# A change to a kernel

A Trainium2 kernel in raw Bass for eight cores. Each change is traced through the code before it is run; then its result is given, and at the end why.

## The inputs

From the reference program:

~~~python
D_MODEL = 1024
BATCH = 32
SEQ = 256
DEPTH = 1
DEC_BATCH = 4
DEC_SEQ = 2048
PAST_LEN = 256
GRID_W = 64
D_MIX = D_MODEL
M_HEADS = 4
M_HEAD_DIM = 128
M_WIDTH = M_HEADS * M_HEAD_DIM
M_CHUNK = 64
A_HEADS = 8
A_NOPE = 64
A_ROPE = 32
A_QK = A_NOPE + A_ROPE
A_VDIM = 64
A_WIDTH = A_HEADS * A_VDIM
Q_LORA = 384
KV_LORA = 256
ROPE_BASE = 10000.0
D_FF = 4 * D_MODEL
EPS = 1e-6
Q_BLOCK = 128
IN_SIZES = (M_WIDTH, M_WIDTH, M_WIDTH, M_WIDTH, 4 * M_HEADS, Q_LORA, KV_LORA, A_ROPE)
N_IN = 4 * M_WIDTH + 4 * M_HEADS + Q_LORA + KV_LORA + A_ROPE
def setup_inputs(seed: int = 0) -> dict:
    key = jax.random.key(seed)
    ks = jax.random.split(key, 32)
    f32 = jnp.float32
    def nrm(k, shape, s):
        return s * jax.random.normal(k, shape, f32)
    L = DEPTH
    i_bias = nrm(ks[20], (L, 2, 1, M_HEADS), 0.1)
    f_bias = jnp.linspace(3.0, 6.0, M_HEADS, dtype=f32) + nrm(ks[21], (L, 2, 1, M_HEADS), 0.1)
    return {
        "x_prompt": nrm(ks[0], (BATCH, SEQ, D_MODEL), 1.0),
        "x_sample": nrm(ks[1], (DEC_BATCH, DEC_SEQ, D_MODEL), 1.0),
        "cache_mla_ckv": nrm(ks[2], (DEC_BATCH, L, PAST_LEN, KV_LORA), 1.0),
        "cache_mla_krope": nrm(ks[3], (DEC_BATCH, L, PAST_LEN, A_ROPE), 1.0),
        "state_mlstm_C": nrm(ks[4], (DEC_BATCH, L, 2, M_HEADS, M_HEAD_DIM, M_HEAD_DIM), 0.05),
        "state_mlstm_n": nrm(ks[5], (DEC_BATCH, L, 2, M_HEADS, M_HEAD_DIM), 0.5),
        "state_mlstm_m": jax.random.uniform(ks[6], (DEC_BATCH, L, 2, M_HEADS), f32, -1.0, 2.0),
        "c": nrm(ks[7], (DEC_BATCH, D_MODEL), 1.0),
        "c_ctx": nrm(ks[8], (D_MODEL,), 1.0),
        "norm1_g": 1.0 + nrm(ks[9], (L, D_MODEL), 0.02),
        "norm2_g": 1.0 + nrm(ks[10], (L, D_MODEL), 0.02),
        "w_ada": nrm(ks[11], (L, D_MODEL, 6 * D_MODEL), 0.5 * D_MODEL ** -0.5),
        "b_ada": nrm(ks[12], (L, 6 * D_MODEL), 0.02),
        "w_in": nrm(ks[13], (L, D_MODEL, N_IN), D_MODEL ** -0.5),
        "mlstm_gate_b": jnp.concatenate([i_bias, f_bias], axis=2).reshape(L, 4 * M_HEADS),
        "mlstm_norm_g": 1.0 + nrm(ks[14], (L, M_WIDTH), 0.02),
        "q_lora_g": 1.0 + nrm(ks[15], (L, Q_LORA), 0.02),
        "kv_lora_g": 1.0 + nrm(ks[16], (L, KV_LORA), 0.02),
        "w_q_up": nrm(ks[17], (L, Q_LORA, A_HEADS * A_QK), Q_LORA ** -0.5),
        "w_kv_up": nrm(ks[18], (L, KV_LORA, A_HEADS * (A_NOPE + A_VDIM)), KV_LORA ** -0.5),
        "q_head_g": 1.0 + nrm(ks[19], (L, A_QK), 0.02),
        "k_head_g": 1.0 + nrm(ks[22], (L, A_QK), 0.02),
        "w_out": nrm(ks[23], (L, D_MIX, D_MODEL), D_MIX ** -0.5),
        "w_mlp_up": nrm(ks[24], (L, D_MODEL, D_FF), D_MODEL ** -0.5),
        "w_mlp_down": nrm(ks[25], (L, D_FF, D_MODEL), D_FF ** -0.5),
    }
~~~

## The kernel

This version passes the check below. Parts that the changes do not touch are left out, as marked.

~~~python
import numpy as np
from contextlib import ExitStack
import concourse.bass as bass
import concourse.mybir as mybir
from concourse.bass_utils import run_bass_kernel_spmd
F32 = mybir.dt.float32
BF16 = mybir.dt.bfloat16
AF = mybir.ActivationFunctionType
ALU = mybir.AluOpType
AX = mybir.AxisListType
EPS = 1e-6
NEG = -30000.0
# ... lines 13 to 19 left out
    def of(self, *name):
        return self.sem, self.at.get(name, 0)
# ... lines 22 to 26 left out
    def wait_ge(self, sem, value):
        if value > self.seen.get(id(sem), 0):
            self.eng.wait_ge(sem, value)
            self.seen[id(sem)] = value
class Ring:
    def __init__(self, tiles, where):
        self.tiles, self.where, self.k = tiles, where, 0
        self.freed = [None] * len(tiles)
    def take(self, name, sig, *event):
        i = self.k % len(self.tiles)
        self.k += 1
        before = self.freed[i]
        self.freed[i] = (sig, event)
        self.where[name] = self.tiles[i]
        return self.tiles[i], (before[0].of(*before[1]) if before else (None, 0))
# ... lines 42 to 45 left out
        ring.freed = self.freed[i:i + 1]
# ... lines 47 to 62 left out
def emit(nc, tables):
# ... lines 64 to 106 left out
    at_pe, at_act, at_dve, at_pool = signal("at_pe"), signal("at_act"), signal("at_dve"), signal("at_pool")
    ml_pe, ml_act, ml_dve, ml_pool = signal("ml_pe"), signal("ml_act"), signal("ml_dve"), signal("ml_pool")
# ... lines 109 to 160 left out
    def plan(sfx, isS):
        J = Box()
        J.s, J.isS = sfx, isS
        J.cond = 1 if isS else 0
        J.xin, J.yout = (xs, ys) if isS else (xp, yp)
        J.NT = 16 if isS else 8
        J.NK = 18 if isS else 8
# ... lines 168 to 172 left out
        J.hmaT = N("hmaT", [128, 8, 1024], BF16)
        keep = B.at
        J.qT = N("qT", [128, 4, 1024], BF16)
        J.ktok = N("ktok", [128, J.NT, 512], BF16)
        J.v1 = N("v1", [128, J.NT, 4, 130], BF16)
        J.motok = N("motok", [128, 8, 512], BF16)
        J.R = 96 if isS else 64
        J.G = N("G", [128, 2, J.R], F32)
        J.MX = N("MX", [128, 128], BF16)
        J.ML = N("ML", [128, 128], BF16)
        J.GX = N("GX", [128, 128], BF16)
        J.GL = N("GL", [128, 128], BF16)
        J.WX = N("WX", [128, 128], BF16)
        J.TS = N("TS", [128, 3, J.R], F32)
        J.mb = N("mb", [1, 104], F32)
        mix = B.at
        J.qlnT = N("qlnT", [128, 3, 1024], BF16)
        ckv_at = B.at
        J.ckvT = N("ckvT", [128, 2, J.NK * 128], BF16)
        J.kr = N("kr", [128, J.NK, 32], F32)
        lat = B.at
        if not isS:
            B.at = jobs[0].wu_at
        J.xt = two("xt", [128, 1024], F32)
        J.xnb = two("xnb", [128, 1024], BF16, 4)
        if not isS:
            assert lat <= jobs[0].wu_at and B.at <= jobs[0].wu_at + 16384
            B.at = jobs[0].wu_at + 16384
        J.ssb = ssb
        hT_at = B.at
        J.hTg = two("hTg", [128, 8, 512], BF16)
        J.mof = two("mof", [128, 512], F32)
        J.latf = two("latf", [128, 672], F32)
        J.lss = two("lss", [128, 2], F32)
        J.qlnb = two("qlnb", [128, 384], BF16)
        J.ckvf = two("ckvf", [128, 256], F32)
        J.ckvb = two("ckvb", [128, 256], BF16)
        if isS:
            J.ctxb = N("ctxb", [128, 2, 256], BF16)
        in_end = B.at
        J.wi = N("wi", [128, 8, 2736], BF16, True)
        assert B.at <= B.end - 8 * 2736 * 2
        if isS:
            B.at = hT_at
            J.wab = two("waba", [128, 8, 512], BF16, 4)
            assert B.at <= B.end - 8 * 2736 * 2
        B.at = lat
        J.KT = N("KT", [128, 8, J.NK * 128], BF16)
        if isS:
            J.QT = N("QT", [128, 8, 1024], BF16)
        J.V = N("V", [128, J.NK, 4, 192], BF16)
        if not isS:
            J.QT = N("QT", [128, 8, 1024], BF16)
            B.at = max(B.at, in_end)
        wgb_at = B.at
        J.Tq = N("Tq", [128, 8, 64], F32)
        J.sqk = two("sqk", [128, 8, 64], F32)
        J.qn = two("qn", [128, 8, 96], BF16)
        J.krb = N("krb", [128, J.NK, 32], BF16)
        J.onesr = N("onesr", [128, 128], F32)
        J.A = N("A", [128, 128], F32)
        J.gr = N("gr", [128, 128], F32)
        J.Mr = N("Mr", [128, 128], F32)
        J.Wr = N("Wr", [64, 128], F32)
        J.wr = N("wr", [128, 128], F32)
        J.flr = N("flr", [64, 128], F32)
        J.rem = two("rem", [64, 128], F32)
        J.mid = two("mid", [64, 128], BF16)
        J.lastc = N("lastc", [128, 2], F32)
        J.mcol = N("mcol", [128, 4], F32)
        J.dg = N("dg", [128, 128], F32)
        J.endrow = N("endrow", [1, 256], F32)
        J.mt = N("mt", [1, 32], F32)
        skr_at = B.at
        J.skr = N("skr", [128, J.NK], F32)
        J.ssk = N("ssk", [128, J.NK, 8], F32)
        J.ssq = two("ssq", [128, 8], F32)
        end = B.at
        B.at = base
        J.wq = N("wq", [128, 3, 768], BF16)
        J.wkv = N("wkv", [128, 2, 1024], BF16)
        J.sqq = N("sqq", [128, 8, 96], F32)
        J.cs = N("cs", [128, 16, 64], F32)
        assert B.at <= base + 16384
        B.at = junk_at
        J.rt = two("rt", [128, 8, 32], F32)
        B.at = ckv_at if isS else end
        J.Eb = two("Eb", [128, 1024], BF16, 3)
        J.rcpb = N("rcpb", [128, 1024], F32)
        if isS:
            B.at = wgb_at
            J.wgb = two("wabb", [128, 8, 512], BF16)
            assert B.at <= skr_at
        B.at = base
        J.ocp = N("ocp", [128, 1024], F32)
# ... lines 268 to 274 stand in the diff
        NCH = len(J.chains)
        J.Cst = two("Cst", [128, 4, 129], F32, 2)
        if not isS:
            at = B.at
            B.at = jobs[0].out_end
            J.Cst = J.Cst + [N("Cst%d" % ci, [128, 4, 129], F32) for ci in range(2, NCH)]
            assert B.at <= B.end - 16384
            B.at = at
        J.Cd = two("Cd", [128, 4, 129], F32, NCH)
        J.Cbs = two("Cbs", [128, 4, 129], BF16, NCH)
        J.kT = N("kT", [128, 4, 1024], BF16)
        J.hsum = N("hsum", [128, 8, 512], F32)
        J.Dm = two("Dm", [128, 512], F32)
        J.Pm = two("Pm", [128, 512], BF16)
        J.qs = two("qs", [128, 512], BF16)
        J.kw = two("kw", [128, 512], BF16)
        J.dn = two("dn", [128, 8], F32)
        J.mg = two("mg", [128, 512], F32)
        J.sqh = N("sqh", [128, 512], F32)
        J.hs = two("hs", [128, 4], F32)
        J.hmtok = two("hmtok", [128, 512], BF16)
        J.wo = N("wo", [128, 8, 1024], BF16, True)
        assert B.at <= B.end - 16384
        J.row_of = {}
        for d, s, tiles, full in J.chains:
            for i, tile in enumerate(tiles):
                if isS:
                    J.row_of[(d, tile)] = (32 + 4 * i) if not d else (4 * (i - 8) if full[i] else 64 + 4 * i)
                else:
                    J.row_of[(d, tile)] = 32 * (1 - d) + 16 * i + 4 * s
        J.blocks = [(0, True, 32), (32, False, 68), (64, True, 0)] if isS else [(0, True, 0), (32, False, 48)]
        J.units, at, done, place = [], {}, set(), [0] * NCH
        for u, ci in enumerate(turns):
            d, s, tiles, full = J.chains[ci]
            x = Box()
            x.u, x.ci, x.d, x.i = u, ci, d, place[ci]
            x.tile, x.full = tiles[x.i], full[x.i]
            x.row = J.row_of[(d, x.tile)]
            x.state = isS or x.i > 0
            x.feeds = x.i + 1 < len(tiles) and full[x.i + 1]
            x.next = J.row_of[(d, tiles[x.i + 1])] if x.i + 1 < len(tiles) else None
            x.prev = at.get(ci, -1)
            x.first = x.full and x.tile not in done
            x.last = x.full and x.tile in done
            if x.full:
                done.add(x.tile)
            at[ci] = u
            place[ci] += 1
            J.units.append(x)
        J.last_of = at
        J.fulls = [x.u for x in J.units if x.full]
        J.ends = [x.u for x in J.units if x.last]
        for x in J.units:
            x.f = J.fulls.index(x.u) if x.full else None
            x.e = J.ends.index(x.u) if x.last else None
        J.order = [J.units[u].tile for u in J.ends]
        B.at = keep
        J.xmid = N("xmid", [128, 8, 1024], F32)
        J.h2T = N("h2T", [128, 8, 1024], BF16)
        J.wu_at = B.at
        J.wu = two("wu", [128, 8, 1024], BF16)
        J.wd = two("wd", [128, 8, 1024], BF16)
        J.rl = two("rl", [128, 512], BF16)
        J.tmpy = two("tmpy", [128, 1024], F32)
        assert not isS or B.at <= B.end - 8 * 2736 * 2
        J.tmpx = two("tmpx", [128, 1024], F32)
        J.ssc = two("ssc", [128, 4], F32)
        J.xnc = two("xnc", [128, 1024], BF16, 4)
        J.out_end = B.at
        assert B.at <= B.end - 16384
        B.at = base
        J.ub = two("ub", [128, 8, 512], BF16)
        return J
    jobs.append(plan("S", True))
    jobs.append(plan("P", False))
    rope_v = rope_cs.rearrange("(j p) d -> p j d", p=128)
    wi_v = w_in.rearrange("(c p) n -> p c n", p=128)
    wa_v = w_ada.rearrange("(c p) n -> p c n", p=128)
    wu_v = w_up.rearrange("(c p) n -> p c n", p=128)
    wd_v = w_dn.rearrange("(f p) n -> p f n", p=128)
# ... lines 355 to 446 left out
    def by_act(J, h):
        return h == 7 if J.isS else h not in (1, 4)
# ... lines 449 to 453 left out
    def tensor_program(q):
        rings = [Ring(t, where) for t in ps_p]
        q.wait_ge(*ada_dve.of("scT", 1))
        for b in range(4):
            ps, freed = rings[2].take(("ada", b), ada_dve, "ada", b)
# ... lines 459 to 461 left out
        for ji, J in enumerate(jobs):
# ... lines 463 to 466 left out
    def tensor_in(q, J, big, trs, sml):
        pe, j = nc.tensor, J.s
        def turn(g, half):
            for k in (2 * half, 2 * half + 1):
                pt, freed = trs.take((j, "hT", g, k), in_dve, j, "hT", g, 2 * k + 1)
# ... lines 472 to 478 left out
        def query(g):
            hT = J.hTg[g % 2]
            for h in range(4):
                ps, freed = sml.take((j, "q", g, h), in_act, j, "q", g, h)
# ... lines 483 to 490 left out
        def keys_values(ti):
            hT, ts = tokens(ti)
            pb, freed = big.take((j, "kv", ti), in_act, j, "v", ti)
# ... lines 494 to 500 left out
        def output_gate(ti):
            hT, ts = tokens(ti)
            pb, freed = big.take((j, "mo", ti), in_act, j, "mo", ti)
# ... lines 504 to 508 left out
        def lowrank(ti):
            hT, ts = tokens(ti)
            pb, freed = big.take((j, "lat", ti), in_dve, j, "latf", ti)
# ... lines 512 to 531 left out
    def tensor_latent(q, J, trs, ti):
        pe, j = nc.tensor, J.s
        if is_own(ti):
            pt, freed = trs.take((j, "qln", ti), in_act, j, "qlnT", ti)
# ... lines 536 to 540 left out
        pt, freed = trs.take((j, "ckv", ti), in_act, j, "ckvT", ti)
        q.wait_ge(*freed)
        if ti < J.NT:
            q.wait_ge(*in_pool.of(j, "ckvb", ti))
            src = J.ckvb[ti % 2][:]
        else:
            q.wait_ge(*l_ctx.of(j))
            src = J.ctxb[:, ti - J.NT, :]
        for c in range(2):
            mm = pe.transpose(pt[:, c * 128:(c + 1) * 128], src[:, c * 128:(c + 1) * 128], identb[:])
        mm.then_inc(*in_pe(j, "ckv", ti))
    def tensor_attend(q, J, big, trs, sml):
# ... lines 553 to 557 left out
        for what, i in prep_order(J):
            if what == "latent":
                tensor_latent(q, J, trs, i)
            elif what == "kv":
                pb, freed = big.take((j, "akv", i), at_act, j, "v", i)
# ... lines 563 to 568 left out
            elif what == "kf":
                p, b = i
                k0, k1 = key_blocks(J)[b]
                q.wait_ge(*in_act.of(j, "ckvT", k1 // 128 - 1))
                ps, freed = sml.take((j, "kf", i), at_act if (p + b) % 2 else at_dve, j, "kf", i)
                q.wait_ge(*freed)
                for c in range(2):
                    mm = pe.matmul(ps[:, 0:k1 - k0], lhsT=J.wkv[:, c, p * 128:(p + 1) * 128], rhs=J.ckvT[:, c, k0:k1], start=c == 0, stop=c == 1)
                mm.then_inc(*at_pe(j, "kf", i))
            elif what == "q":
                pb, freed = big.take((j, "aq", i), at_dve, j, "r1", i)
                q.wait_ge(*freed)
                q.wait_ge(*in_act.of(j, "qlnT", i))
                for nb in range(2):
                    for c in range(3):
                        mm = pe.matmul(pb[:, nb * 512:nb * 512 + 384], lhsT=J.qlnT[:, c, i * 128:(i + 1) * 128], rhs=J.wq[:, c, nb * 384:(nb + 1) * 384], start=c == 0, stop=c == 2)
                mm.then_inc(*at_pe(j, "aq", i))
            elif what == "kr":
                t0, t1 = kr_blocks(J)[i]
                pt, freed = trs.take((j, "krT", i), at_act, j, "krT", i)
                q.wait_ge(*freed)
                q.wait_ge(*at_pool.of(j, "krb"))
                for t in range(t0, t1):
                    mm = pe.transpose(pt[0:32, (t - t0) * 128:(t - t0 + 1) * 128], J.krb[:, t, :], identb[:])
                mm.then_inc(*at_pe(j, "krT", i))
            elif what == "rows on TensorE":
                if i == 0:
                    q.wait_ge(*rows_free)
                tensor_rows(q, J, i)
            elif what == "qT":
                pt, freed = trs.take((j, "qT", i), at_act, j, "qT", i)
                q.wait_ge(*freed)
                q.wait_ge(*at_dve.of(j, "nope", i))
                q.wait_ge(*at_pool.of(j, "rope", i))
                for h in range(8):
                    mm = pe.transpose(pt[0:96, h * 128:(h + 1) * 128], J.qn[i % 2][:, h, :], identb[:])
                mm.then_inc(*at_pe(j, "qT", i))
        tensor_heads(q, J)
    def tensor_heads(q, J):
        pe, j = nc.tensor, J.s
        items = [(h, i) for h in range(8) for i in range(len(head_items(J)))]
        if J.isS:
            st, po, px = Ring(ps_h[0][0:2], where), Ring(ps_h[0][2:3], where), Ring(ps_h[2], where)
        else:
            st, po = Ring(ps_a[0][0:2], where), Ring(ps_a[0][2:4], where)
        def modulation(n):
            b, t = (n - MOD_FROM) // MOD_ITEMS, (n - MOD_FROM) % MOD_ITEMS
            if not 0 <= b < 8:
                return
            w = J.wgb[b % 2]
            if t == 0:
                q.wait_ge(*l_wab[b % 2].of(b))
            k, c = (t // 8, t % 8) if b in GATES else (0, t)
            if c == 0:
                _, freed = px.take(("ada2", b, k), ada_dve, "ada2", b, k)
                q.wait_ge(*freed)
            ps = where[("ada2", b, k)]
            if b in GATES:
                mm = pe.matmul(ps[:, :], lhsT=scT[:, c, k:k + 1].to_broadcast([128, 128]), rhs=w[:, c, :], start=c == 0, stop=c == 7)
            else:
                f = t // 4
                for c in (t % 4 * 2, t % 4 * 2 + 1):
                    mm = pe.matmul(ps[:, 2 * f:2 * f + 2], lhsT=w[:, c, f * 128:(f + 1) * 128], rhs=scT[:, c, :], start=c == 0, stop=c == 7)
            if t % 8 == 7 if b in GATES else t == 15:
                mm.then_inc(*ada_pe("ada2", b, k))
        def scores(n):
            h, i = items[n]
            ps, freed = st.take((j, "st", n), at_act, j, "E", n)
            q.wait_ge(*freed)
            for kt, q0, col, w in head_items(J)[i]:
                mm = pe.matmul(ps[:, col:col + w], lhsT=J.KT[0:96, h, kt * 128:(kt + 1) * 128], rhs=J.QT[0:96, h, q0:q0 + w], start=True, stop=True)
            mm.then_inc(*at_pe(j, "st", n))
        q.wait_ge(*l_rep.of(j))
        q.wait_ge(*at_act.of(j, "qT", 7))
        q.wait_ge(*at_act.of(j, "rk"))
        q.wait_ge(*at_pool.of(j, "one"))
        q.wait_ge(*ml_dve.of(j, "TS"))
        q.wait_ge(*at_dve.of(j, "kf", (3, len(key_blocks(J)) - 1)))
        q.wait_ge(*at_dve.of(j, "r1", 7))
        scores(0)
# ... lines 649 to 655 stand in the diff
            if n + 2 < len(items):
                scores(n + 2)
            E = J.Eb[n % 3]
            for kt, q0, col, w in head_items(J)[i]:
                fst = kt == 0 if J.isS else kt % 2 == 0
                lst = kt == 17 if J.isS else kt % 2 == 1
                if J.isS and i == 0:
                    q.wait_ge(*at_dve.of(j, "ocp", h - 1, q0))
                mm = pe.matmul(o[:, q0:q0 + w], lhsT=values(J, kt, h), rhs=E[:, col:col + w], start=fst, stop=lst)
            mm.then_inc(*at_pe(j, "pv", n))
            if J.isS:
                modulation(n)
    def tensor_rows(q, J, k):
        pe, j, R, ps = nc.tensor, J.s, J.R, ps_r
        if k == 0:
            q.wait_ge(*ml_act.of(j, "lf"))
            pe.transpose(ps[0:R, 0:128], J.G[:, 0, :], identf[:])
            pe.transpose(ps[0:R, 128:256], J.G[:, 1, :], identf[:]).then_inc(*ml_pe(j, "gates"))
        elif k == 1:
            q.wait_ge(*ml_dve.of(j, "lastc"))
            for i in range(2):
                mm = pe.transpose(ps[0:1, 256 + i * 128:256 + i * 128 + R], J.lastc[0:R, i:i + 1], identf[0:R, 0:R])
            mm.then_inc(*ml_pe(j, "ends"))
        elif k == 2:
            q.wait_ge(*ml_dve.of(j, "m"))
            for b0, back, m0 in J.blocks:
                mm = pe.matmul(ps[b0:b0 + 32, 0:1], lhsT=J.mb[0:1, m0:m0 + 32], rhs=J.onesr[0:1, 0:1], start=True, stop=True)
            mm.then_inc(*ml_pe(j, "m0"))
        elif k == 4:
            q.wait_ge(*ml_dve.of(j, "dg"))
            q.wait_ge(*ml_act.of(j, "fl"))
            pe.transpose(ps[:, 0:64], J.flr[0:64, :], identf[0:64, 0:64])
            pe.transpose(ps[:, 128:128 + R], J.wr[0:R, :], identf[0:R, 0:R])
            pe.matmul(ps[:, 256:256 + R], lhsT=J.onesr[0:R, :], rhs=J.dg[0:R, 0:R], start=True, stop=True).then_inc(*ml_pe(j, "TS"))
    def tensor_mlstm(q, J):
        pe, j = nc.tensor, J.s
        big, trs, sml = ps_m
        trs = Ring(trs, where)
        pD, pS, pW = sml
        pO, pU = (b[:, :].rearrange("p (b x) -> p b x", b=2) for b in big)
        q.wait_ge(*l_masks.of(1))
        q.wait_ge(*at_act.of(j, "E", 8 * len(head_items(J)) - 1))
        def ahead(x):
            if not x.full:
                return
            u, cols = x.u, slice(x.tile * 128, (x.tile + 1) * 128)
            before = J.fulls[x.f - 1] if x.f else -1
            q.wait_ge(*at_dve.of(j, "hma", 7 if J.isS else 6))
            if x.first:
                pt, freed = trs.take((j, "kT", x.tile), ml_act, j, "kT", x.tile)
                q.wait_ge(*freed)
                for h in range(4):
                    mm = pe.transpose(pt[:, h * 128:(h + 1) * 128], J.ktok[:, x.tile, h * 128:(h + 1) * 128], identb[:])
                mm.then_inc(*ml_pe(j, "kT", x.tile))
            q.wait_ge(*ml_dve.of(j, "TS"))
            q.wait_ge(*ml_act.of(j, "D", before))
            heads = slice(x.row, x.row + 4)
            pe.matmul(pD[:, :], lhsT=J.GX[:, :], rhs=selb[:, heads].unsqueeze(2).to_broadcast([128, 4, 128]), start=True, stop=False)
            pe.matmul(pD[:, :], lhsT=J.GL[:, :], rhs=selb[:, heads].unsqueeze(2).to_broadcast([128, 4, 128]), start=False, stop=False)
            pe.matmul(pD[:, :], lhsT=identb[:], rhs=maskb[:, x.d, :].unsqueeze(1).to_broadcast([128, 4, 128]), start=False, stop=False)
            for h in range(4):
                one = selb[:, x.row + h:x.row + h + 1]
                pe.matmul(pD[:, h * 128:(h + 1) * 128], lhsT=one.to_broadcast([128, 128]), rhs=J.MX[:, :], start=False, stop=False)
                mm = pe.matmul(pD[:, h * 128:(h + 1) * 128], lhsT=one.to_broadcast([128, 128]), rhs=J.ML[:, :], start=False, stop=h == 3)
            mm.then_inc(*ml_pe(j, "D", u))
            q.wait_ge(*ml_dve.of(j, "Pm", before))
            q.wait_ge(*at_dve.of(j, "hma", 7))
            if J.isS:
                q.wait_ge(*ada_dve.of("ada2", 7, 1))
            q.wait_ge(*ml_act.of(j, "kT", x.tile))
            for h in range(4):
                mm = pe.matmul(pS[:, h * 128:(h + 1) * 128], lhsT=J.kT[:, h, cols], rhs=J.qT[:, h, cols], start=True, stop=True)
            mm.then_inc(*ml_pe(j, "S", u))
            if x.state:
                q.wait_ge(*ml_dve.of(j, "qs", before))
                for h in range(4):
                    mm = pe.matmul(pW[:, h * 128:(h + 1) * 128], lhsT=selb[:, x.row + h:x.row + h + 1].to_broadcast([128, 128]), rhs=J.WX[:, :], start=True, stop=True)
                mm.then_inc(*ml_pe(j, "W", u))
        def main(x):
            u = x.u
            if x.full:
# ... lines 737 to 749 left out
            q.wait_ge(*(ml_pool if x.full else ml_dve).of(j, "kw", u))
# ... lines 751 to 753 left out
        def ending(x):
            pt, freed = trs.take((j, "hm", x.tile), ml_act, j, "hmT", x.tile)
# ... lines 756 to 760 left out
        n = len(J.units)
# ... lines 762 to 765 left out
        for s in range(-1, n + 3):
            if 0 <= s + 1 < n:
                ahead(J.units[s + 1])
            if 0 <= s < n:
                main(J.units[s])
            if 0 <= s - 3 < n and J.units[s - 3].last:
                ending(J.units[s - 3])
# ... lines 773 to 775 left out
    def tensor_project(q, J, big, k):
        pe, j, ti = nc.tensor, J.s, J.order[k]
        pb, freed = big.take((j, "out", k), oo_dve, j, "tmpx", k)
# ... lines 779 to 785 left out
    def tensor_out(q, J, big, trs, sml):
        pe, j = nc.tensor, J.s
        def turn(g):
            for k in range(4):
                pt, freed = trs.take((j, "h2", g, k), oo_dve, j, "h2", g, 2 * k + 1)
# ... lines 791 to 797 left out
        def up(qq, g):
            q.wait_ge(*l_wu[qq % 2].of(j, qq))
            for fb in range(8):
                ps, freed = sml.take((j, "up", qq, g, fb), up_act, j, "rl", qq, g, fb)
# ... lines 802 to 806 left out
        def down(qq, g):
            q.wait_ge(*l_wd[qq % 2].of(j, qq))
            for tt in range(4):
                ti = g * 4 + tt
                pb, freed = big.take((j, "dn", qq, ti), up_dve, j, "tmpy", qq, ti)
# ... lines 812 to 836 left out
        for ji, J in enumerate(jobs):
# ... lines 838 to 913 left out
    def scalar_attend(q, J):
        act, j = nc.scalar, J.s
        q.wait_ge(*ada_dve.of("ghn"))
        for what, i in prep_order(J):
            if what == "latent":
                scalar_latent(q, J, i)
            elif what == "kv":
                pb = where[(j, "akv", i)]
                q.wait_ge(*at_pe.of(j, "akv", i))
                q.wait_ge(*at_dve.of(j, "ssk", i - 2))
# ... lines 924 to 933 left out
            elif what == "q":
                q.wait_ge(*at_pe.of(j, "aq", i))
                q.wait_ge(*at_dve.of(j, "ssq", i - 1))
                act.activation(out=J.sqq[:].rearrange("p (t h) d -> p t (h d)", t=2), in_=where[(j, "aq", i)][:, :].rearrange("p (t x) -> p t x", t=2)[:, :, 0:384], func=AF.Square).then_inc(*at_act(j, "sqq", i))
                ss = J.ssq[i % 2]
                q.wait_ge(*at_dve.of(j, "ssq", i))
# ... lines 940 to 956 left out
        q.wait_ge(*at_dve.of(j, "ss"))
# ... lines 958 to 961 left out
    def scalar_heads(q, J):
        act, j = nc.scalar, J.s
        NI = len(head_items(J))
        q.wait_ge(*at_act.of(j, "rk"))
        def inverse(h):
            o, s = halves(h)
            q.wait_ge(*at_pe.of(j, "pv", h * NI + NI - 1))
            q.wait_ge(*at_dve.of(j, "hma", h - 2))
# ... lines 970 to 972 left out
        for h in range(8):
            for i in range(NI):
                n = h * NI + i
# ... lines 976 to 979 left out
                else:
                    for kt, q0, col, w in head_items(J)[i]:
                        e = act.activation(out=J.Eb[n % 3][:, col:col + w], in_=where[(j, "st", n)][:, col:col + w], func=AF.Exp, scale=J.ssk[:, kt, h:h + 1])
                    e.then_inc(*at_act(j, "E", n))
            if h and by_act(J, h - 1):
# ... lines 985 to 1004 left out
    def scalar_mlstm(q, J):
# ... lines 1006 to 1010 left out
        def ahead(x):
            if not x.full:
                return
            if x.first:
                q.wait_ge(*ml_pe.of(j, "kT", x.tile))
                q.wait_ge(*at_dve.of(j, "hma", 7))
# ... lines 1017 to 1025 left out
        def squared(x):
            q.wait_ge(*ml_dve.of(j, "h", x.u))
            q.wait_ge(*ml_dve.of(j, "hred", J.units[J.ends[x.e - 1]].tile if x.e else -1))
# ... lines 1029 to 1038 left out
        n = len(J.units)
        for s in range(-1, n + 3):
            if 0 <= s + 1 < n:
                ahead(J.units[s + 1])
            if 0 <= s - 2 < n and J.units[s - 2].last:
                normed(J.units[s - 2])
            if 0 <= s - 1 < n:
                main(J.units[s - 1])
            if 0 <= s - 1 < n and J.units[s - 1].last:
                squared(J.units[s - 1])
            if 0 <= s - 3 < n and J.units[s - 3].last:
                ending(J.units[s - 3])
# ... lines 1051 to 1069 left out
    def featured(q, ps, kind, half, event):
        dve, f = nc.vector, slice(4 * half, 4 * half + 4)
        src = ps[:, 0:8].rearrange("p (k r) -> p r k", r=2)
        bias = badaT[:, kind, f].unsqueeze(1).to_broadcast([128, 2, 4])
        out = ab[:, :, kind ^ 1, f]
        if kind % 2 == 0:
            dve.tensor_tensor(out=out, in0=src, in1=bias, op=ALU.add).then_inc(*ada_dve(*event))
        else:
            gain = ngT[:, kind // 2, f].unsqueeze(1).to_broadcast([128, 2, 4])
            dve.scalar_tensor_tensor(out=out, in0=src, scalar=1.0, in1=bias, op0=ALU.add, op1=ALU.add).then_inc(*ada_dve("sum", kind, half))
# ... lines 1080 to 1090 left out
        for ji, J in enumerate(jobs):
# ... lines 1092 to 1131 left out
            q.wait_ge(*in_pool.of(j, "ckvb", ti - 2))
            dve.scalar_tensor_tensor(out=J.ckvf[k2][:], in0=lf[:, 384:640], scalar=ls[:, 1:2], in1=gkvbc[:], op0=ALU.mult, op1=ALU.mult).then_inc(*in_dve(j, "ckvf", ti))
        first = J.isS
        for what, i in in_order(J):
            if what == "norm" and (J.isS or i >= 4):
                vector_norm(q, J, i)
            elif what == "turn":
                if first:
                    q.wait_ge(*l_adac.of(1))
                    for b in range(4):
                        q.wait_ge(*ada_pe.of("blk", b))
                        featured(q, where[("ada", b)], b // 2, b % 2, ("ada", b))
                    q.wait_ge(*ada_dve.of("ada", 3))
                    first = False
                turn(*i)
            elif what == "lat":
                if i == 0:
                    if not J.isS:
                        q.wait_ge(*o_y[1].of("S", 7))
                    dve.memset(J.v1[:, :, :, 128:129], 1.0).then_inc(*in_dve(j, "v1"))
                lowrank(i)
        if J.isS:
            dve.tensor_scalar(out=ghr[:, 64:128], in0=ghr[:, 64:128], scalar1=float(96 ** -0.5), scalar2=None, op0=ALU.mult).then_inc(*ada_dve("gqh"))
            dve.scalar_tensor_tensor(out=ghn[:, 2:3], in0=ghn[:, 0:1], scalar=float(96 ** -0.5), in1=ghn[:, 1:2], op0=ALU.mult, op1=ALU.mult).then_inc(*ada_dve("ghn"))
    def swapped(ap):
        return ap.rearrange("p n (s d) -> p n s d", s=2)[:, :, ::-1, :]
    def split(ap):
        return ap.rearrange("p n (s d) -> p n s d", s=2)
    def vector_attend(q, J):
        dve, j = nc.vector, J.s
        gq = ghr[:, 64:96].unsqueeze(1)
        q.wait_ge(*ada_dve.of("ghn"))
        for what, i in prep_order(J):
            if what == "kv":
                q.wait_ge(*at_act.of(j, "sqk", i))
                dve.tensor_reduce(out=J.ssk[:, i, :], in_=J.sqk[i % 2][:], axis=AX.X, op=ALU.add).then_inc(*at_dve(j, "ssk", i))
            elif what == "kf":
                p, b = i
                if not (p + b) % 2:
                    k0, k1 = key_blocks(J)[b]
                    q.wait_ge(*at_pe.of(j, "kf", i))
                    for e in range(2):
                        r = slice(e * 64, e * 64 + 64)
                        dve.tensor_scalar(out=J.KT[0:64, 2 * p + e, k0:k1], in0=where[(j, "kf", i)][r, 0:k1 - k0], scalar1=ghn[r, 2:3], scalar2=None, op0=ALU.mult).then_inc(*at_dve(j, "kf", i))
            elif what == "q":
                pb = where[(j, "aq", i)][:, :].rearrange("p (t x) -> p t x", t=2)[:, :, 0:384].rearrange("p t (h d) -> p t h d", h=4)
                qn, ss = J.qn[i % 2][:].rearrange("p (t h) d -> p t h d", t=2), J.ssq[i % 2]
                q.wait_ge(*at_act.of(j, "sqq", i))
                q.wait_ge(*at_pool.of(j, "rope", i - 2))
                dve.tensor_reduce(out=ss[:], in_=J.sqq[:], axis=AX.X, op=ALU.add).then_inc(*at_dve(j, "ssq", i))
                r0, r1 = (r[:].rearrange("p (t h) d -> p t h d", t=2) for r in J.rt)
                q.wait_ge(*at_pool.of(j, "rsum", i - 1))
                if J.isS:
                    q.wait_ge(*at_pool.of(j, "Tq"))
                    for t in range(2):
                        rows = slice(4 * t, 4 * t + 4)
                        c0 = J.Tq[:, i, 0:32].unsqueeze(1).to_broadcast([128, 4, 32])
                        c1 = J.Tq[:, i, 32:64].unsqueeze(1).to_broadcast([128, 4, 32])
                        dve.tensor_tensor(out=J.rt[0][:, rows, :], in0=pb[:, t, :, 64:96], in1=c0, op=ALU.mult).then_inc(*at_dve(j, "r0", i))
                        dve.tensor_tensor(out=split(J.rt[1][:, rows, :]), in0=swapped(pb[:, t, :, 64:96]), in1=split(c1), op=ALU.mult).then_inc(*at_dve(j, "r", i))
                else:
                    g4 = gq.unsqueeze(1).to_broadcast([128, 2, 4, 32])
                    dve.tensor_tensor(out=r0, in0=pb[:, :, :, 64:96], in1=g4, op=ALU.mult).then_inc(*at_dve(j, "r", i))
                q.wait_ge(*at_act.of(j, "rq", i))
                q.wait_ge(*at_pe.of(j, "qT", i - 2))
                rs = ss[:].rearrange("p (t h) -> p t h", t=2).unsqueeze(3).to_broadcast([128, 2, 4, 64])
                dve.tensor_tensor(out=qn[:, :, :, 0:64], in0=pb[:, :, :, 0:64], in1=rs, op=ALU.mult).then_inc(*at_dve(j, "nope", i))
                at_dve.at[(j, "r1", i)] = at_dve.n
            elif what == "rows":
                vector_rows(q, J, i)
        q.wait_ge(*at_pool.of(j, "kr2"))
        dve.tensor_reduce(out=J.skr[:], in_=kr_squares(J), axis=AX.X, op=ALU.add).then_inc(*at_dve(j, "skr"))
        q.wait_ge(*at_dve.of(j, "skr"))
        dve.tensor_tensor(out=J.ssk[:], in0=J.ssk[:], in1=J.skr[:].unsqueeze(2).to_broadcast([128, J.NK, 8]), op=ALU.add).then_inc(*at_dve(j, "ss"))
        vector_factors(q, J)
        NI = len(head_items(J))
        def head(h):
            o, s = halves(h)
            po, src = where[(j, "o", h)], where[(j, "o", h)]
            if by_act(J, h):
# ... lines 1212 to 1223 stand in the diff
            dve.tensor_tensor(out=J.hmaT[o, 4 + h // 2, :], in0=src[o, :], in1=J.rcpb[o, :], op=ALU.mult).then_inc(*at_dve(j, "hma", h))
        def modulation(b, k):
            ps = where[("ada2", b, k)]
            q.wait_ge(*ada_pe.of("ada2", b, k))
            if b in GATES:
                dst = (g1bc if b < 4 else g2bc)[:, k, (b % 2) * 512:(b % 2 + 1) * 512]
                q.wait_ge(*l_gb.of(3))
                dve.tensor_tensor(out=dst, in0=ps[:, :], in1=dst, op=ALU.add).then_inc(*ada_dve("ada2", b, k))
            else:
                featured(q, ps, 2 + (b - 2) // 2, b % 2, ("ada2", b, 0))
        def early(u):
            q.wait_ge(*at_pe.of(j, "st", 8 * NI - 1))
            vector_weighted(q, J, J.units[u])
# ... lines 1237 to 1243 stand in the diff
        dve, j, R, ps = nc.vector, J.s, J.R, ps_r
        def turned(ap, back):
            return ap[:, ::-1] if back else ap
        if k == 0:
            dve.memset(J.onesr[:], 1.0).then_inc(*ml_dve(j, "onesr"))
            dve.memset(J.ML[64:128, :], 0.0).then_inc(*ml_dve(j, "ML0"))
            dve.memset(J.GL[64:128, :], 0.0).then_inc(*ml_dve(j, "GL0"))
            if not J.isS:
                dve.memset(J.mb[:], 0.0).then_inc(*ml_dve(j, "mb"))
        elif k == 1:
            q.wait_ge(*ml_pe.of(j, "gates"))
            q.wait_ge(*ml_dve.of(j, "onesr"))
            for b0, back, _ in J.blocks:
                b = slice(b0, b0 + 32)
                dve.tensor_tensor_scan(out=turned(J.A[b, :], back), data0=J.onesr[b, :], data1=turned(ps[b, 128:256], back), initial=0.0, op0=ALU.mult, op1=ALU.add).then_inc(*ml_dve(j, "A"))
            q.wait_ge(*ml_dve.of(j, "A"))
            dve.tensor_tensor(out=J.gr[0:R, :], in0=ps[0:R, 0:128], in1=J.A[0:R, :], op=ALU.add).then_inc(*ml_dve(j, "g"))
            q.wait_ge(*ml_dve.of(j, "g"))
            for b0, back, _ in J.blocks:
                b = slice(b0, b0 + 32)
                dve.tensor_tensor_scan(out=turned(J.Mr[b, :], back), data0=turned(J.gr[b, :], back), data1=turned(J.gr[b, :], back), initial=LOW, op0=ALU.max, op1=ALU.max).then_inc(*ml_dve(j, "P"))
            q.wait_ge(*ml_dve.of(j, "P"))
            for b0, back, _ in J.blocks:
                b, e = slice(b0, b0 + 32), 0 if back else 127
                dve.tensor_copy(out=J.lastc[b, 0:1], in_=J.A[b, e:e + 1]).then_inc(*ml_dve(j, "lastA"))
                dve.tensor_copy(out=J.lastc[b, 1:2], in_=J.Mr[b, e:e + 1]).then_inc(*ml_dve(j, "lastc"))
        elif k == 2:
            q.wait_ge(*ml_pe.of(j, "ends"))
            dve.tensor_copy(out=J.endrow[:].rearrange("o (k x) -> o k x", k=2)[:, :, 0:R], in_=ps[0:1, 256:512].rearrange("o (k x) -> o k x", k=2)[:, :, 0:R]).then_inc(*ml_dve(j, "endrow"))
            q.wait_ge(*ml_dve.of(j, "endrow"))
            if J.isS:
                q.wait_ge(*l_m.of(1))
                for part, (m0, r0) in enumerate(((0, 64), (68, 32), (32, 0))):
                    for h in range(4):
                        if part == 2:
                            q.wait_ge(*ml_dve.of(j, "m1", h))
                        one = dve.tensor_tensor_scan(out=J.mb[0:1, m0 + 4 + h:m0 + 36:4], data0=J.endrow[0:1, 128 + r0 + h:128 + r0 + 32:4], data1=J.endrow[0:1, r0 + h:r0 + 32:4], initial=J.mb[0:1, m0 + h:m0 + h + 1], op0=ALU.max, op1=ALU.subtract)
                        one.then_inc(*ml_dve(j, "m1" if part == 0 else "m", *((h,) if part == 0 else ())))
            else:
                mb = J.mb[0:1, 0:96].rearrange("o (d x) -> o d x", d=2)
                A, P = (J.endrow[0:1, i * 128:i * 128 + 64].rearrange("o (d x) -> o d x", d=2) for i in range(2))
                mt = J.mt[0:1, :].rearrange("o (d x) -> o d x", d=2)
                for i in range(2):
                    q.wait_ge(*ml_dve.of(j, "mb" if i == 0 else "m1"))
                    dve.tensor_tensor(out=mt, in0=P[:, :, 16 * i:16 * i + 16], in1=mb[:, :, 16 * i:16 * i + 16], op=ALU.max).then_inc(*ml_dve(j, "mt", i))
                    q.wait_ge(*ml_dve.of(j, "mt", i))
                    dve.tensor_tensor(out=mb[:, :, 16 * i + 16:16 * i + 32], in0=mt, in1=A[:, :, 16 * i:16 * i + 16], op=ALU.subtract).then_inc(*ml_dve(j, "m" if i else "m1"))
        elif k == 3:
            q.wait_ge(*ml_pe.of(j, "m0"))
            dve.tensor_copy(out=J.mcol[0:R, 0:1], in_=ps[0:R, 0:1]).then_inc(*ml_dve(j, "m0"))
            q.wait_ge(*ml_dve.of(j, "m0"))
            dve.tensor_scalar(out=J.mcol[0:R, 1:2], in0=J.lastc[0:R, 1:2], scalar1=J.mcol[0:R, 0:1], scalar2=-1.0, op0=ALU.max, op1=ALU.mult).then_inc(*ml_dve(j, "nM"))
            dve.tensor_scalar(out=J.Mr[0:64, :], in0=J.Mr[0:64, :], scalar1=J.mcol[0:64, 0:1], scalar2=None, op0=ALU.max).then_inc(*ml_dve(j, "M"))
            q.wait_ge(*ml_act.of(j, "dec"))
            dve.tensor_scalar(out=J.dg[0:R, 0:R], in0=identf[0:R, 0:R], scalar1=J.mcol[0:R, 2:3], scalar2=None, op0=ALU.mult).then_inc(*ml_dve(j, "dg"))
        else:
            q.wait_ge(*ml_pool.of(j, "W1"))
            dve.tensor_tensor(out=J.WX[64:128, :], in0=J.Wr[:], in1=J.WX[0:64, :], op=ALU.subtract).then_inc(*ml_dve(j, "W2"))
    def vector_factors(q, J):
        dve, j, src = nc.vector, J.s, ps_r[:, 0:384].rearrange("p (k x) -> p k x", k=3)
        q.wait_ge(*ml_pe.of(j, "TS"))
        dve.tensor_copy(out=J.TS[:, 0, 0:64], in_=src[:, 0, 0:64]).then_inc(*ml_dve(j, "TSf"))
        dve.tensor_copy(out=J.TS[:, 1:3, :], in_=src[:, 1:3, 0:J.R]).then_inc(*ml_dve(j, "TS"))
    def vector_weighted(q, J, x):
        dve, j = nc.vector, J.s
        q.wait_ge(*ml_pe.of(j, "U", x.u - 2))
        dve.tensor_tensor(out=J.kw[x.u % 2][:].rearrange("p (h c) -> p h c", h=4), in0=J.ktok[:, x.tile, :].rearrange("p (h c) -> p h c", h=4), in1=J.TS[:, 1, x.row:x.row + 4].unsqueeze(2).to_broadcast([128, 4, 128]), op=ALU.mult).then_inc(*ml_dve(j, "kw", x.u))
    def vector_mlstm(q, J):
        dve, j = nc.vector, J.s
        pS, pW = ps_m[2][1], ps_m[2][2]
        pO, pU = (b[:, :].rearrange("p (b x) -> p b x", b=2)[:, :, 0:258] for b in ps_m[0])
        O4 = pO.rearrange("p b (h c) -> p b h c", c=129)
        q.wait_ge(*ml_dve.of(j, "TS"))
        q.wait_ge(*at_pe.of(j, "pv", 8 * len(head_items(J)) - 1))
        def four(ap):
            return ap.rearrange("p (h c) -> p h c", h=4)
        def ahead(x):
            u, cols = x.u, slice(x.tile * 128, (x.tile + 1) * 128)
            if not x.full:
                if u >= 2:
# ... lines 1324 to 1334 left out
        def main(x):
            u = x.u
            if x.full:
# ... lines 1338 to 1364 left out
        def normed(x):
# ... lines 1366 to 1368 left out
            if x.e >= 2:
                q.wait_ge(*ml_pe.of(j, "hm", J.units[J.ends[x.e - 2]].tile))
            dve.tensor_tensor(out=four(J.hmtok[k][:]), in0=four(J.mg[k][:]), in1=J.hs[k][:].unsqueeze(2).to_broadcast([128, 4, 128]), op=ALU.mult).then_inc(*ml_dve(j, "hm", x.tile))
        n = len(J.units)
        for s in range(-1, n + 3):
            if 0 <= s + 1 < n:
                ahead(J.units[s + 1])
            if 0 <= s < n:
                main(J.units[s])
            if 0 <= s - 2 < n and J.units[s - 2].last:
                normed(J.units[s - 2])
            if 0 <= s - 1 < n and J.units[s - 1].last:
                squared(J.units[s - 1])
# ... lines 1382 to 1435 left out
        S = jobs[0]
# ... lines 1437 to 1441 left out
        for ji, J in enumerate(jobs):
# ... lines 1443 to 1491 left out
    def gpsimd_attend(q, J):
# ... lines 1493 to 1515 left out
        def rope(i):
            r0, r1 = J.rt
            q.wait_ge(*at_dve.of(j, "r", i))
# ... lines 1519 to 1534 left out
        if J.isS:
# ... lines 1536 to 1538 left out
            q.wait_ge(*at_dve.of(j, "ss"))
# ... lines 1540 to 1543 left out
    def gpsimd_mlstm(q, J):
# ... lines 1545 to 1551 left out
        def weighted(x):
            if not x.full:
# ... lines 1554 to 1556 left out
        behind = {x.prev: x for x in J.units if x.prev >= 0}
        weighted(J.units[0])
        if J.isS:
            for x in J.units:
# ... lines 1561 to 1563 left out
        for x in J.units:
            if x.u + 1 < len(J.units):
                weighted(J.units[x.u + 1])
# ... lines 1567 to 1569 left out
            if x.last:
                k = x.e % 2
                q.wait_ge(*ml_dve.of(j, "h", x.u))
                if x.e >= 2:
                    q.wait_ge(*ml_dve.of(j, "hm", J.units[J.ends[x.e - 2]].tile))
                pool.tensor_tensor(out=J.mg[k][:], in0=J.hsum[:, x.tile, :], in1=J.motok[:, x.tile, :], op=ALU.mult).then_inc(*ml_pool(j, "mg", x.tile))
    def gpsimd_out(q, J):
        pool, j = nc.gpsimd, J.s
        q.wait_ge(*ml_dve.of(j, "C", len(J.units) - 1))
        q.wait_ge(*ml_pe.of(j, "U", len(J.units) - 1))
# ... lines 1580 to 1612 left out
        for ji, J in enumerate(jobs):
# ... lines 1614 to 1681 left out
    def sync_out(q, J):
        q.wait_ge(*ml_pe.of(J.s, "U", len(J.units) - 1))
# ... lines 1684 to 1699 left out
    for J in jobs:
        J.up_before = up_before
# ... lines 1702 to 1749 left out
    for core in range(8):
# ... lines 1751 to 1789 left out
    for core in range(8):
# ... lines 1791 to 1810 left out
~~~

## The check

Each version is built for the chip and then run in the instruction-level simulator with its race detector on. The run must end, and the outputs must be finite and agree with the reference within bounds. A version can fail by a data race, a semaphore race, a deadlock, NaN or inf, wrong values, a read of memory that it has not written, or a refusal by the build. The simulator fills memory that was never written with NaN and refuses most reads of bytes that still belong to an earlier tile. The race detector takes semaphore waits and drains, with what follows from them, as order. Queue order serves between TensorE's matmuls and transposes, except in the row-tile case below; on another engine it does not order a compute instruction's write after an earlier compute instruction's read, whatever the distance. It also counts as data races, when nothing orders them, two engines on one PSUM bank and 32-partition quadrant, reads included; two matmuls from different row tiles of one tiling mode into one bank and quadrant; and two Pool instructions in which different Q7 cores both read or both write the same 16 partitions, the cores being counted from each operand's start partition. A wait on an engine's compute instruction covers its earlier compute instructions. Most reads of SBUF or PSUM bytes last written under another tensor's name are refused, padding included.

## Change 1, to the kernel above

~~~diff
--- before.py
+++ after.py
@@ -268,7 +268,7 @@
         B.at = mix
         if isS:
             J.chains = [(0, 0, list(range(8)), [True] * 8), (1, 0, list(range(15, -1, -1)), [False] * 8 + [True] * 8)]
-            turns = [1, 1, 1, 1, 0] * 2 + [1, 0] * 6 + [1] * 2
+            turns = [1, 0] * 8 + [1] * 8
         else:
             J.chains = [(d, s, [2 * s + d, 2 * s + 1 - d], [True] * 2) for s in range(4) for d in range(2)]
             turns = list(range(8)) * 2
@@ -649,7 +649,8 @@
         scores(1)
         for n, (h, i) in enumerate(items):
             if i == 0:
-                o, freed = po.take((j, "o", h), at_dve, j, "hma", h)
+                gone = ("hma", h) if by_act(J, h) else ("ocp", h, 512)
+                o, freed = po.take((j, "o", h), at_dve, j, *gone)
                 if not J.isS:
                     q.wait_ge(*freed)
             q.wait_ge(*at_act.of(j, "E", n))
@@ -1212,12 +1213,11 @@
                 q.wait_ge(*at_act.of(j, "rcp", h))
             else:
                 q.wait_ge(*at_pe.of(j, "pv", h * NI + NI - 1))
-                if J.isS:
-                    src = J.ocp
-                    q.wait_ge(*at_dve.of(j, "hma", h - 1))
-                    for q0 in (0, 512):
-                        dve.tensor_copy(out=J.ocp[:, q0:q0 + 512], in_=po[:, q0:q0 + 512]).then_inc(*at_dve(j, "ocp", h, q0))
-                    q.wait_ge(*at_dve.of(j, "ocp", h, 512))
+                src = J.ocp
+                q.wait_ge(*at_dve.of(j, "hma", h - 1))
+                for q0 in (0, 512):
+                    dve.tensor_copy(out=J.ocp[:, q0:q0 + 512], in_=po[:, q0:q0 + 512]).then_inc(*at_dve(j, "ocp", h, q0))
+                q.wait_ge(*at_dve.of(j, "ocp", h, 512))
                 q.wait_ge(*at_dve.of(j, "hma", h - 2))
                 dve.reciprocal(out=J.rcpb[o, :], in_=src[s, :]).then_inc(*at_dve(j, "rcp", h))
                 q.wait_ge(*at_dve.of(j, "rcp", h))
@@ -1237,7 +1237,7 @@
         work = [(NI * h + NI, head, (h,)) for h in range(8)]
         if J.isS:
             work += [(MOD_FROM + MOD_ITEMS * b + (8 * k + 8 if b in GATES else 16), modulation, (b, k)) for b in range(8) for k in range(2 if b in GATES else 1)]
-            work += [(8 * NI - 1, early, (u,)) for u in range(2)]
+            work += [(8 * NI - 1, early, (u,)) for u in range(2) if not J.units[u].full]
         for _, step, of in sorted(work, key=lambda x: x[0]):
             step(*of)
     def vector_rows(q, J, k):
~~~

### Trace

**Step 1. The diff, hunk by hunk.**
- `turns` for job S: the unit order of two mLSTM chains. It touches every `x.u`, `x.prev`, `x.first`, `x.last`, `J.order`, and the slots taken by `u % 2`.
- `tensor_heads`: the event that frees an `o` tile in `po` becomes `("ocp", h, 512)` for heads not done by ACT. Only P waits on it.
- `head(h)` in `vector_attend`: the PSUM to `J.ocp` copy now runs in P too, for h = 1 and 4.
- `early`: runs only for those of units 0 and 1 that are not full.

**Step 2. Does the new list fit the chains?** `[1, 0] * 8 + [1] * 8` holds 16 ones and 8 zeros, 24 units. Chain 1 has 16 tiles and chain 0 has 8. The old list holds 8+6+2 = 16 ones and 2+6 = 8 zeros. `tiles[x.i]` stays in range.

**Step 3. Units by hand.**
- Unit 0: chain 1, tile 15, not full.
- Unit 1: chain 0, tile 0, full, first.
- Unit 14: tile 8, not full, `feeds` true.
- Unit 15: chain 0, tile 7, full, first.
- Units 16 to 23: chain 1, tiles 7 down to 0, all `last`.

In the old list units 16 to 23 were also the last ones, with tiles 4, 5, 3, 6, 2, 7, 1, 0. So `J.ends` is unchanged and each `x.e` maps to the same unit. `row_of` does not depend on `turns`.

**Step 4. Can unit 16 read `hsum` or `kT` too early?** Tile 7 is first at unit 15 and last at unit 16. The old order had the same adjacency with tile 4. `kT` is guarded by `q.wait_ge(*ml_act.of(j, "kT", x.tile))` before S. The `hsum` add sits in left-out lines of `main` on DVE, whose waits go by unit or tile.

**Step 5. Does a run of one chain deadlock?** Units 16 to 23 each follow their own predecessor; the old order had this among full units only at 22 to 23, and among non-full ones at 0 to 3 and 5 to 8. Take u = 18. TensorE issues `ahead(19)` and then `main(18)`, later `ahead(20)` and then `main(19)`. `ahead(20)` waits for D, Pm and qs of unit 19. D(19) comes from ACT `ahead(19)`, at s = 18. The printed schedule puts no `main(19)` before these, and DVE `ahead(19)` comes before its `main(18)`. If the state for unit 19 comes from `main(18)` on any engine, it hangs on TensorE's `main(18)`, which is issued before `ahead(20)`. No cycle appears. On Pool, `ml_dve.of(j, "h", x.u)` for unit 18 needs DVE `main(18)`, and the `hm` wait for e = 2 concerns unit 16, normed by DVE at s = 18. Neither needs `main(19)`.

**Step 6. First full unit at 1 instead of 4: PSUM.** TensorE `ahead(1)` runs at s = 0, before `main(0)`. Its first act is the wait for `("hma", 7)`, so the head tiles are read out before pT or pD is written; `("ada2", 7, 1)` is waited for before pS. The same waits guarded unit 4. Could the wait for hma 7 hang now that it precedes `main(0)`? `head(7)` needs ACT's `rcp` and the last pv; `early(0)` needs only the last scores and `U` of unit -2, which is value 0. None needs the mLSTM, so it ends.

**Step 7. `kw`.** In `ahead`, non-full units are weighted only under `u >= 2`, so unit 0 still needs `early`, and the filter keeps it. Unit 1 is full, and TensorE waits on `ml_pool` for it. Without the filter DVE and Pool would both have written `kw[1]`. From `mix`, `kw` starts near 43088 and KT spans 17664 to 54528, so `kw` lies over KT, and Pool's write of `kw[1]` must follow the scores that read those bytes. Formerly unit 4 could draw order from `U` of unit 2; unit 1 has no such predecessor. Is the order there? The waits at the head of `gpsimd_mlstm` are left out. `weighted(J.units[0])` in P is a full unit with no predecessor, also over KT, so the routine must serve such a first write there; whether its wait is conditional is not printed. This is a residual risk, not a finding.

**Step 8. First states.** Chain 0 needs its starting state at unit 1, not 4. Pool's pass over all units before its main loop is left out, and so is TensorE's wait. Cd and Cbs lie over `Eb`; unit 0's own state already needed that region freed.

**Step 9. `ocp` in P: whose bytes?** `J.ocp` is placed at `base`, 4096 bytes, inside `J.wq` (3*768*2 = 4608). DVE's first copy follows the wait for `pv` of head 1, a TensorE instruction behind every `aq` matmul, so wq's readers are done. S's `ub` was there earlier, but the load of wq already had to wait for that. P's `Eb` and `rcpb` lie at `end`, away from it. P's `ub` comes in the later MLP, behind h2 and the up matmuls.

**Step 10. Is `ocp` whole when read?** Two copies fill columns 0 to 511 and 512 to 1023 on 128 partitions. The old code read both halves `src[o]` and `src[s]` of the same PSUM tile over 1024 columns, so pv writes them all. The wait on `("ocp", h, 512)` precedes `reciprocal`. Between h = 1 and h = 4 the wait on `hma` 3 covers DVE's read for head 1.

**Step 11. Operands.** The final product now has two SBUF inputs, `src[o, :]` and `rcpb[o, :]`, starting on the same partition. The Trainium skill's VectorE page ties the hang to inputs starting in different quadrants; that does not arise. One PSUM input per copy is legal.

**Step 12. Does the earlier release race?** In P, `po` has two tiles: head 1 takes the second, and head 3 waits for `("ocp", 1, 512)`. That is the later copy, and a wait on it covers the 0 to 511 copy. After it DVE reads only `J.ocp`, and ACT's `inverse` runs only for `by_act` heads. Head 4's tile goes to head 6 likewise. For ACT heads the event remains `hma`. In S the ring's `freed` is not waited on; `ocp` of h-1 is waited for by column, as before.

**Step 13. Output order.** `J.order` becomes 7 to 0. Tile 0 came last before too, and `tensor_project` indexes by k. The old order was no tidier, and no printed line that uses `J.order` depends on parity of tiles.

**Step 14. Weighing.** No certain fault shows. The riskiest access is Pool's `kw[1]` write over KT for unit 1, whose waits are left out; among the printed ones it is TensorE's reuse of `o` for head 3, closed by `gone = ... ("ocp", h, 512)`. The forecast is that the version passes.

Verdict before the run: it passes the check (chance of passing: 81 in 100).

### Result

The version passed the check. It also gave the right result on a Trainium2 chip.

## Why change 1 passed

A near version failed with a data race:

~~~text
RaceCondition: Single-core race (core 0)
WRITE(kw1_S_163) without proper synchronization with prior op WRITE(kw1_S_163) which is DVE instruction #301, but this WRITE is only synchronized with DVE instructions through #297.
Prior Instruction I-10182 : DVE TensorTensor out=[dt.bfloat16@kw1_S_163_set:[[512, 128], [1, 512]]] in=[dt.bfloat16@ktok_S_66_set:[[8192, 128], [1, 512]], dt.float32@TS_S_75_set+128:[[288, 128], [1, 4], [0, 128]]] op=AluOpType.mult  update:S[ml_dve]++1
[cut]
~~~

From that version to this one:

~~~diff
--- before.py
+++ after.py
@@ -1238,5 +1238,5 @@
         if J.isS:
             work += [(MOD_FROM + MOD_ITEMS * b + (8 * k + 8 if b in GATES else 16), modulation, (b, k)) for b in range(8) for k in range(2 if b in GATES else 1)]
-            work += [(8 * NI - 1, early, (u,)) for u in range(2)]
+            work += [(8 * NI - 1, early, (u,)) for u in range(2) if not J.units[u].full]
         for _, step, of in sorted(work, key=lambda x: x[0]):
             step(*of)
~~~

The place that could most easily have broken is `kw` of unit 1. With `turns = [1, 0] * 8 + [1] * 8`, unit 1 becomes chain 0, tile 0, which is full, and TensorE then takes its `kw` from Pool: `q.wait_ge(*(ml_pool if x.full else ml_dve).of(j, "kw", u))`. `early` would still let DVE write the same `kw[1]`. The filter `if not J.units[u].full` removes that DVE write.

The near version differs only there. Its prior instruction #301 is a DVE multiply into `kw1_S_163`; its `TS` operand has offset 128. With `J.R` = 96, 128 is 96 + 32, and row 32 is `J.row_of[(0, 0)]`: unit 1 through `vector_weighted`. The later write's instruction is cut from the message, but it also goes to `kw1_S`. With the new `turns` every odd unit of S is full, and TensorE takes the `kw` of a full unit from `ml_pool`, so that write is Pool's; the message has it ordered only after DVE #297.

The deciding rule comes from the code and the message: one buffer, two writing engines, no wait between. In the passing kernel before the change, units 0 and 1 were both chain 1 and not full, so `early` was the right writer for both.

In P, the earlier release of `o` is held by `gone = ("hma", h) if by_act(J, h) else ("ocp", h, 512)`, since DVE's later reads go to `J.ocp`.

The trace in hindsight. Two steps hold a false clause, and neither changes the verdict. In step 5, unit 16 does not directly follow its own predecessor, which is unit 14; only units 17 to 23 do. In step 7, P's `kw` is not over `KT`: counted from `mix` without padding, P's `KT` spans 11264 to 27648 and its `kw` starts at 61664, so P's first write was no evidence about S's. Step 7 decided it: it saw that without the filter DVE and Pool would both write `kw[1]`, which is the near version's failure. Recounted: 24 units, 16 ones and 8 zeros; the old last tiles 4, 5, 3, 6, 2, 7, 1, 0; in S, `kw` at 43088 past `mix` if nothing is padded, inside `KT`'s 17664 to 54528.

Step 7's doubt, whether Pool's first `kw[1]` write follows the readers of `KT`, rested on left-out lines; the pass settles it for the simulator. Steps 4 and 8 rested on left-out lines of `main` and of Pool's first pass, and step 9 on the unseen load of `wq`; the pass shows no race there.

To carry over. When a reordering changes which kind of unit stands at an index, check every place that picks the writing engine by index against every place that picks it by kind, so that one buffer does not get two unordered writers.
